# Two conditioned layers of gated FFNs, attention and a gated linear recurrence

A Trainium2 kernel in Tile, and a series of changes to it. Each change is traced through the code, then its result is given.

The kernel first records its work as a list of ops in `Program`, each with an engine, a cost, and the buffers it reads and writes; `pr.schedule()` then orders the list and each `o.fn()` emits its instructions in that order. Weights arrive by DMA in `raw` buffers, are split into a rounded half `h` by the scalar engine and a remainder `lo` by the vector engine, and are multiplied in three passes into PSUM banks. In `ffn`, gate and up tiles fill `ys`, some tiles in pairs by `quarters` with a later `turn()` that transposes them, and `chunk(c)` multiplies two entries of `ys` by the down weights. The `hook` calls slip the modulation loads in between. Order comes from the dependencies that `op` derives from each buffer's `hist` and takes from `after`, and places in a ring are given to the op that first writes a buffer.

## The inputs

The reference program's inputs, by name, type and shape:

~~~text
x: float32 [1, 256, 1024]
c: float32 [1, 1024]
mod_w: float32 [2, 1024, 9216]
mod_b: float32 [2, 9216]
norm_g: float32 [2, 3, 1024]
ffn_w_gu: float32 [2, 2, 1024, 5632]
ffn_w_down: float32 [2, 2, 2816, 1024]
sb_w_qkv: float32 [1, 1024, 3072]
sb_w_o: float32 [1, 1024, 1024]
lru_w_in: float32 [1, 1024, 2560]
lru_conv_w: float32 [1, 4, 1280]
lru_conv_b: float32 [1, 1280]
lru_w_r: float32 [1, 10, 128, 128]
lru_b_r: float32 [1, 1280]
lru_w_i: float32 [1, 10, 128, 128]
lru_b_i: float32 [1, 1280]
lru_lambda: float32 [1, 1280]
lru_w_out: float32 [1, 1280, 1024]
final_norm_g: float32 [1024]
~~~

## The kernel

This version passes the check below. Parts that the changes do not touch are left out, as marked.

~~~python
from contextlib import ExitStack
import concourse.bass as bass
import concourse.tile as tile
from concourse import mybir
from concourse._compat import with_exitstack
F32 = mybir.dt.float32
F32R = mybir.dt.float32r
BF16 = mybir.dt.bfloat16
AF = mybir.ActivationFunctionType
ALU = mybir.AluOpType
PSUM = bass.MemoryType.PSUM
P = 128
T = 256
TX = T + 2
D = 1024
KD = D // P
DFF = 2816
NF = DFF // P
DR = 1280
NR = DR // P
NB = NR // 2
S = 384
EPS = 1e-6
NEG = -1e30
LRU_C = 8.0
MAC = 0.5
CH = 2048
HALF = 1024
SQ = 8
NFIRST = 2
LAT0, RATE0, RATE = 1250.0, 404.0, 360.0
LAT1 = 1250.0
LASTY = 900.0
LATEX = 4
XQ, NXQ = (range(1, 2), range(2, 4), range(4, 5), range(5, KD)), 2
SMALL = {k: (HALF // 2,) * 4 for k in (1, 2, 3, 7)}
EARLY, MID, LATE = 6, 1, 9
AHEAD = {(1, 0): 3}
KICK0, COPIED, PLAIN = (1, 4), (7,), 2
HXPAD, HKPAD, ARPAD = 112, 16, 104
SKIP = 1
PAIRS, OPENED, KICKED = {1: (9, 16), 3: (9, 14, 19)}, {1: (2, 4, 11, 18, 21), 3: (2, 4, 11, 16)}, {}
AWAY, JOIN, TURN = {1: 5, 3: 5}, {1: {4: 1, 6: 1, 8: 1, 12: 1, 18: 1, 20: 1}, 2: {5: 1, 8: 1, 10: 1, 13: 1, 15: 1, 18: 1, 20: 1}, 3: {5: 1, 8: 1, 11: 1, 13: 1, 16: 1, 18: 1}}, {1: (21,)}
HURRY = 15e3
WIDE = (4, 0)
PUTS = ((0, 0, 2, "SP"), (0, 2, 3, "SP"), (0, 5, 3, "ACT"), (1, 0, 3, "SP"), (1, 3, 3, "ACT"), (1, 6, 2, "SP"))
CR = 8
SCORES = 1450.0
VALUES = 1400.0
OFF_NG = 0
OFF_MB = OFF_NG + 6 * KD
OFF_FG = OFF_MB + 2 * 9 * KD
OFF_CW = OFF_FG + KD
OFF_CB = OFF_CW + 4 * NR
OFF_BR = OFF_CB + NR
OFF_BI = OFF_BR + NR
OFF_LAM = OFF_BI + NR
NPAR = OFF_LAM + NR
NP0 = OFF_MB + 3 * KD
TABLES = {
    "silu": "silu_and_others",
    "sqrt": "sqrt_and_others",
    "lnexp": "natural_log_exp_and_others",
    "sig": "sigmoid_and_others",
    "exp": "exp_and_others",
    "gelu": "gelu_apprx_tanh_and_others",
}
TABLE_NS = 1283.0
CELL = P
LOOK, MARGIN, RULE = 6, 500.0, 6e4
class Space:
    def __init__(self, name, cells, view, prev=()):
        self.name, self.cells, self.view, self.prev = name, cells, view, prev
        self.queue, self.head, self.live = [], 0, 0
        self.exclusive = False
        self.last = 0.0
        self.free = [0.0] * cells
# ... lines 78 to 87 left out
    def drained(self):
        return self.head == len(self.queue) and self.live == 0
class Buf:
    def __init__(self, space=None, n=1, ap=None, name=""):
        self.space, self.n, self.fixed, self.name = space, n, ap, name
        self.at, self.uses, self.hist, self.all, self.users = None, 0, {}, [], []
    def __call__(self):
        return self.fixed if self.fixed is not None else self.space.view(self.at, self.n)
class Half:
    def __init__(self, buf, j):
        self.buf, self.j = buf, j
    def __call__(self):
        return self.buf.space.half(self.buf.at + self.j)
class Set(Buf):
    def __call__(self):
        return self.space.view(self.at, self.n)[:, 16:]
class Moving(Buf):
    def __call__(self):
        return self.space.moving(self.at)
# ... lines 107 to 109 left out
LAT = {"PE": 230.0, "ACT": 210.0, "DVE": 170.0, "DMA": 3500.0, "POOL": 200.0}
START = {"PE": 1170.0, "DVE": 2840.0, "ACT": 1960.0, "DMA": 1640.0}
SAME = {"PE": 0.0, "ACT": 140.0, "DVE": 60.0, "DMA": 0.0, "POOL": 100.0}
class Program:
    def __init__(self):
        self.ops, self.loads = [], {}
        self.pe = 0.0
    def op(self, eng, cost, fn, r=(), w=(), after=(), table=None, lat=None):
        o = Op()
        o.eng, o.cost, o.fn, o.table, o.lat = eng, cost, fn, table, lat
        o.deps, o.succ, o.allocs, o.seq = {}, [], [], len(self.ops)
        o.nominal = self.pe if eng == "PE" else None
        if eng == "PE":
            self.pe += cost
            self.last_pe = o
        bufs = set()
        for acc, write in ((r, False), (w, True)):
            for b in acc:
                b, part = b if isinstance(b, tuple) else (b.buf, b.j) if isinstance(b, Half) else (b, None)
                bufs.add(b)
                if write and b.space is not None and not b.hist:
                    o.allocs.append(b)
                    b.space.queue.append(b)
                parts = list(b.hist) if part is None else [part, None]
                for q in parts:
                    h = b.hist.get(q)
                    if h is None:
                        continue
                    if h[0] is not None:
                        o.deps[h[0]] = True
                    if write:
                        for x in h[1]:
                            o.deps.setdefault(x, False)
                if write:
                    if part is None:
                        b.hist = {None: [o, []]}
                    else:
                        b.hist[part] = [o, []]
                else:
                    b.hist.setdefault(part, [None, []])[1].append(o)
        for x in after:
            o.deps.setdefault(x, False)
        o.deps.pop(o, None)
        for b in bufs:
            b.uses += 1
            b.users.append(o)
            if b.space is not None and b.space.exclusive:
                for x in b.all:
                    if x.eng != eng:
                        o.deps[x] = True
                b.all.append(o)
        o.bufs = bufs
        self.ops.append(o)
        return o
    @staticmethod
    def lag(a, b, data):
        if a.eng == b.eng:
            return SAME[a.eng] if data else 0.0
        return (a.lat or LAT[a.eng]) if data else 100.0
# ... lines 169 to 341 left out
def pieces(k):
    return SMALL.get(k, (HALF, HALF))
def starts(k):
    return [sum(pieces(k)[:i]) for i in range(len(pieces(k)))]
def first_order():
    yield "x", 0, 0, 4 * T
    yield "x", 4, 0, 4 * T + NP0
    for k in range(KD):
        yield "m1", k, 0, D
        yield "m0", k, 0, D
        for a, n in zip(starts(k), pieces(k)):
            yield "gu", k, a, n
def c_act(n, psum=False, ptr=0):
    return (51.0 if psum else 93.0) + 0.8333 * n + 93.0 * ptr
def c_dve(n):
    return 68.0 + 1.042 * n
def c_mm(n, passes=3):
    return (432.0 if passes == 4 else 114.0 * passes) * max(n, 256) / 256
def c_dma(n, rate=RATE):
    return n * P * 4 / rate + 20.0
@with_exitstack
def trunk(ctx, tc, first_in, cb, par, modw, gu, wdn, qk, wv, wo, win, wri, wout, out):
# ... lines 364 to 371 left out
    const = ctx.enter_context(tc.tile_pool(name="const", bufs=1))
    psum = ctx.enter_context(tc.tile_pool(name="ps", bufs=1, space=PSUM))
    def f32(ap):
        return ap.bitcast(F32)
    def ring(name, n, cols, dt=F32, pl=const, pitch=0):
        if pitch:
            whole = pl.tile([P, n * pitch], dt, tag=name, name=name)
            tiles = [whole[:, i * pitch : i * pitch + cols] for i in range(n)]
        else:
            tiles = [pl.tile([P, cols], dt, tag=f"{name}{i}", name=f"{name}{i}") for i in range(n)]
        return Space(name, n, lambda at, _: tiles[at]), tiles
# ... lines 383 to 386 left out
    def weights(name, odd):
        w = HALF + 32
        whole = const.tile([P, 7 * w + 64 * odd], F32R, tag=name, name=name)
        space = Space(name, 7, None)
        def view(at, moves):
            o = at * w + 32 * ((at + odd + moves) % 2)
            return whole[:, o : o + HALF]
        def both(at, n):
            if n == 1:
                return view(at, 0)
            o = at * w + 32 * ((at + odd) % 2)
            step = w + 32 * ((at + 1 + odd) % 2) - 32 * ((at + odd) % 2)
            return whole[:, o : o + 2 * step].rearrange("p (j n) -> p j n", j=2)[:, :, :HALF]
# ... lines 400 to 402 left out
    const.tile([P, HXPAD], F32, tag="pad0", name="pad0")
    hxr, _ = ring("hx", 20, TX, F32R, pitch=320)
    const.tile([P, HKPAD], F32, tag="pad2", name="pad2")
# ... lines 406 to 422 left out
        def view(which):
            def v(at, n):
                enter(k)
                return phase["tiles"][which][:, at * CELL : (at + n) * CELL]
            return v
# ... lines 428 to 431 left out
    def enter(k):
# ... lines 433 to 438 left out
        pl = st.enter_context(tc.tile_pool(name=f"ph{k}", bufs=1, reuse_waits="tile"))
        tiles = []
        for n, c, dt in zip("rf", phases[k]["size"], phases[k]["dts"]):
            tiles.append(pl.tile([P, c * CELL], dt, name=f"arena{n}{k}") if c else None)
        phase.update(tiles=tiles, stack=st, now=k)
    def fixed(name, cols, dt=F32):
        return const.tile([P, cols], dt, tag=name, name=name)
# ... lines 446 to 477 left out
    def col(off, n=1):
        return pars()[:, off : off + n]
# ... lines 480 to 484 left out
    gbias = Buf(ap=fixed("gbias", KD))
    shr = {(l, q): Buf(ap=fixed(f"sh{l}{q}", 2 * KD, F32R)) for l in range(2) for q in range(3) if l or q}
    fixed("pad1", ARPAD)
    def dma(dst, src, n, w, after=(), lat=None, rate=RATE):
        return pr.op("DMA", c_dma(n, rate), lambda: sp.dma_start(dst(), src), w=w, after=after, lat=lat)
    def act_dma(dst, src, r, w, lat=2600.0):
        return pr.op("ACT", 60.0, lambda: act.dma_start(dst(), src() if callable(src) else src), r, w, lat=lat)
    def A(o, i, f, n, r, w, table=None, psum=False, ptr=0, after=(), **kw):
        def fn():
            act.activation(o(), i(), f, **{k: (v() if callable(v) else v) for k, v in kw.items()})
        return pr.op("ACT", c_act(n, psum, ptr), fn, r, w, after, table)
    def V(fn, n, r, w, cost=None, ptr=0, after=()):
        return pr.op("DVE", cost or c_dve(n) + 62.0 * ptr, fn, r, w, after)
    def load(src, n, name, chain=None, sizes=None, plain=0, homes=(), behind=(), kind=Buf, wide=False):
        homes = list(homes)
        raw = Buf(rawr, name=f"raw_{name}")
        part = None
        if chain is None:
            dma(lambda: raw()[:, :n], src, n, [raw])
        res = []
        if wide and n == CH and not sizes and not homes:
            if chain is not None:
                chain(lambda: raw()[:, :n], src, n, [raw])
            h, lo = Buf(whr, 2, name=f"wh_{name}"), Buf(wlr, 2, name=f"wl_{name}")
            own = ()
            for j in range(2):
                own = [pr.op("ACT", c_act(HALF), lambda j=j: act.activation(Half(h, j)(), raw()[:, j * HALF : (j + 1) * HALF], AF.Copy),
                             [raw], [(h, j)], own)]
            V(lambda: dve.tensor_tensor(lo(), raw().rearrange("p (j n) -> p j n", j=2), f32(h()), ALU.subtract), CH, [raw, h], [lo])
            return [(Half(h, j), Half(lo, j)) for j in range(2)]
        sizes = sizes or [min(n - a, HALF) for a in range(0, n, HALF)]
        for j, m in enumerate(sizes):
            a = sum(sizes[:j])
            if chain is not None:
                part = a
                chain(lambda a=a, m=m: raw()[:, a : a + m], src[j] if isinstance(src, list) else src[:, a : a + m], m, [(raw, a)])
            if len(res) < plain:
                res.append((raw, part))
                continue
            h, lo = (Set(homes.pop(0), 9) if homes else kind(ring_, name=f"{w}_{name}")
                     for ring_, w in ((whr, "wh"), (wlr, "wl")))
            def fh(h=h, a=a, m=m):
                act.activation(h()[:, :m], raw()[:, a : a + m], AF.Copy)
            def fl(h=h, lo=lo, a=a, m=m):
                dve.tensor_tensor(lo()[:, :m], raw()[:, a : a + m], f32(h()[:, :m]), ALU.subtract)
            pr.op("ACT", c_act(m), fh, [(raw, part)], [h], behind if res else ())
            V(fl, m, [(raw, part), h], [lo])
            res.append((h, lo))
        return res
    class Acc:
        def __init__(self, name):
            self.b = Buf(banks, name=name)
            self.started = False
        def group(self, part, o, w, wc, xs, xc, stop, parts=(None,), passes=(0, 1, 2), m=None):
            b = self.b
            start = not self.started
# ... lines 541 to 543 left out
            def fn():
                seq = ((wh, xh), (wh, xl), (wl, xh))
                for n, i in enumerate(passes):
                    u, v = seq[i]
                    c = slice(0, m if i == 1 else None)
                    pe.matmul(o(b())[:, c], wc(u()), xc(v())[:, c], start=start and n == 0,
                              stop=stop and n == len(passes) - 1, skip_group_check=True)
            n = xs_n[0]
            ws = [wh] * (passes != (2,)) + [wl] * (2 in passes)
            rd = ws + [(xh, q) for q in parts if passes != (1,)] + [(xl, q) for q in parts[:1] if 1 in passes]
            if not start:
                rd.append((b, "start"))
            wr = [(b, part)] + ([(b, "start")] if start else [])
            return pr.op("PE", c_mm(n, len(passes)), fn, rd, wr)
    xs_n = [T]
    def group32(acc, part, o, w, wc, x32, xc, n, stop):
        b = acc.b
        start = not acc.started
        acc.started = True
        pr.op("PE", c_mm(n, 4), lambda: pe.matmul(o(b()), wc(w()), xc(x32()), start=start, stop=stop, skip_group_check=True),
              [w, x32] + ([] if start else [(b, "start")]), [(b, part)] + ([(b, "start")] if start else []))
    def group(acc, part, o, w, wc, xs, xc, n, stop, parts=(None,), passes=(0, 1, 2), m=None):
        xs_n[0] = n
        return acc.group(part, o, w, wc, xs, xc, stop, parts, passes, m)
    def mod_tile(l, s, w, t, after=(), lat=None, rate=RATE, home=None, behind=(), hurry=None):
        m = mraw[l, s, w]
        raw = home or Buf(modr)
        src = at_[f"m{w}", t, 0] if (l, s) == (0, 0) and w < 2 else modw[l, (s * 3 + w) * KD + t]
        load_ = dma(raw, src, D, [raw], after, lat, rate)
        def fn():
            dve.scalar_tensor_tensor(raw(), raw(), 1.0, cact(), ALU.mult, ALU.mult, accum_out=m()[:, t : t + 1])
        v = V(fn, D, [raw, cact] + list(behind), [raw, (m, t)])
        if hurry:
            v.nominal = pr.pe + hurry
        return load_
    def mod_final(l, s, w, t0=0, n=KD):
# ... lines 580 to 623 left out
            def fn():
                for i in range(2):
                    pe.matmul(b()[:, :T], none_, y[i](), start=i == 0, stop=i == 1)
# ... lines 627 to 669 left out
    def norm(gen, q):
        for d in range(KD):
            norm_chunk(gen, d, q)
        other_copy(gen)
    def other_copy(gen, after=()):
        h2, l2 = hkick[gen] = copies(*hcur[gen][0], after)
    def copies(hi, lo, after=()):
        h2, l2 = Buf(hkr), Buf(hkr)
        A(h2, lambda: f32(hi()[:, :T]), AF.Copy, T, [hi], [h2], after=after)
        V(lambda: dve.tensor_copy(l2(), f32(lo()[:, :T])), T, [lo, h2], [l2])
        return h2, l2
    def down(l, s, nxt, srcs, ys, nlast, hook=None, post=None, n32=0, kicks=(0,), turns=False, parts=False):
        accs = [Acc(f"acc_{l}_{s}_{i}") for i in range(5)]
        place = [(accs[d // 2], d % 2) for d in range(7)] + [(accs[4], 0)]
# ... lines 684 to 700 left out
                def fn(w=w):
                    dve.scalar_tensor_tensor(x[d]()[:, w], acc.b()[:, j * T + w.start : j * T + w.stop], gate()[:, d : d + 1],
                                             x[d]()[:, w], ALU.mult, ALU.add)
# ... lines 704 to 755 left out
    def kick_op(acc, j, key=None):
        b = acc.b
        pr.op("PE", 130.0, lambda: pe.matmul(b()[:, j * T : j * T + 64], zero[:, :P], ident[:, :64], start=False, stop=False,
                                             skip_group_check=True), [(b, "start")], [(b, j if key is None else key)])
# ... lines 760 to 771 left out
        def evict(i, g):
            b, t, c = accs[i][g].b, Buf(tr), Buf(bcr)
            V(lambda: dve.tensor_scalar(c()[:, :1], b()[:, T : T + 1], b()[:, T + 1 : TX], scale[g], ALU.add, ALU.mult), 1, [b], [c],
              ptr=1, after=[lows[gen]])
            V(lambda: dve.scalar_tensor_tensor(t(), b()[:, :T], scale[g], q(), ALU.mult, ALU.mult), T, [b, q], [t],
              after=[lows[gen]])
            return t, c, lambda: c()[:, :1]
# ... lines 779 to 781 left out
    def swiglu_tile(acc, y):
        b = acc.b
        sg, a = Buf(sgr), Buf(ar)
        A(sg, lambda: b()[:, :T], AF.Silu, T, [(b, (0, 0))], [sg], table="silu", psum=True)
        V(lambda: dve.tensor_tensor(a(), b()[:, T:], sg(), ALU.mult), T, [(b, (1, 0)), sg], [a])
        split(y, a, T)
    def split(y, a, n):
        A(y[0], a, AF.Copy, n, [a], [y[0]])
        V(lambda: dve.tensor_tensor(y[1](), a(), f32(y[0]()), ALU.subtract), n, [a, y[0]], [y[1]])
    def token_sums(R, gen):
        H = T // 2
        s0, s1 = Buf(modr), Buf(modr)
        def block(i, j):
            return full[gen]()[:, j * 4 * T : (j + 1) * 4 * T].rearrange("p (k t) -> p k t", k=4)[:, :, i * H : (i + 1) * H]
# ... lines 796 to 801 left out
        def raw(i):
            return (s0, s1)[i // 2]()[:, (i % 2) * 4 * H : (i % 2 + 1) * 4 * H]
        def view(i):
            return raw(i).rearrange("p (k t) -> p k t", k=4)
# ... lines 806 to 810 left out
        for i, (u, m, v, rd) in enumerate(steps):
            V(lambda i=i, u=u, m=m, v=v: dve.scalar_tensor_tensor(view(i), u(), m, v(), ALU.mult, ALU.subtract), 4 * H, rd,
              [((s0, s1)[i // 2], i % 2)])
        for i in (2, 1, 0, 3):
            hi, lo = res[i] = Buf(R, 4, name=f"sh{i}"), Buf(R, 4, name=f"sl{i}")
            rd = [((s0, s1)[i // 2], i % 2)]
            A(hi, lambda i=i: raw(i), AF.Copy, 4 * H, rd, [hi])
            V(lambda i=i, hi=hi, lo=lo: dve.tensor_tensor(lo(), raw(i), f32(hi()), ALU.subtract), 4 * H, rd + [hi], [lo])
        h = hcur[gen]
        def own(i, j):
            return lambda k: (*h[k + 4 * j], slice(i * H, (i + 1) * H))
        def summed(i):
            return lambda k: (*res[i], slice(k * H, (k + 1) * H))
        return own(0, 0), own(0, 1), summed(3), own(1, 1), summed(0), summed(1), summed(2)
    def quarters(j, f, F, gen, sums, eye, ys):
        a, b = raws = [Buf(rawr, name=f"raw_p{f + i}") for i in range(2)]
# ... lines 827 to 829 left out
        def of(u):
            t, o = u
            return lambda: t()[:, o : o + D]
        def total(u, v):
            t = Buf(modr, name=f"t{f}")
            V(lambda: dve.tensor_tensor(t(), of(u)(), of(v)(), ALU.add), D, [u[0], v[0]], [t])
            return t, 0
        def halves(u, first=False):
            res = []
            t, o = u
            for c, n in ((0, T), (T, T), (2 * T, 2 * T)) if first else ((0, D),):
                h, lo = (Buf(hxr), Buf(hxr)) if n == T else (Moving(whr, name=f"wh_p{f}"), Moving(wlr, name=f"wl_p{f}"))
                e = 0 if n == T else c
                def fh(h=h, c=c, n=n, e=e):
                    act.activation(h()[:, e : e + n], t()[:, o + c : o + c + n], AF.Copy)
                def fl(h=h, lo=lo, c=c, n=n, e=e):
                    dve.tensor_tensor(lo()[:, e : e + n], t()[:, o + c : o + c + n], f32(h()[:, e : e + n]), ALU.subtract)
                pr.op("ACT", c_act(n), fh, [t], [h])
                V(fl, n, [t, h], [lo])
                res += [(h, lo, e + i * T) for i in range(n // T)]
# ... lines 850 to 852 left out
        w[6] = halves(t3)
        t1 = total(b11, b12)
        t2 = total(b22, t1)
        w[5] = halves(t2)
        w[1] = halves(b21)
        w[4] = halves(t1)
        t4 = total(b21, t2)
        w[3] = halves(t4)
        w[2] = halves(b22)
        def product(i, acc, start):
            for k in range(4):
                xh, xl, c = sums[i](k)
                wh, wl, o = w[i][k]
                def fn(k=k, xh=xh, xl=xl, c=c, wh=wh, wl=wl, o=o):
                    for n, (u, v) in enumerate(((xh, wh), (xh, wl), (xl, wh))):
                        pe.matmul(acc()[:, :T], u()[:, c], v()[:, o : o + T], start=start and k == n == 0, stop=k == 3 and n == 2,
                                  skip_group_check=True)
                pr.op("PE", c_mm(T), fn, [wh, wl, xh, xl] + ([] if start and k == 0 else [acc]), [acc])
        def kept(acc, ring=hpr):
            t = Buf(ring, name=f"p{f}")
            A(t, lambda: acc()[:, :T], AF.Copy, T, [acc], [t], psum=True)
            return t
        def added(t, acc, ring):
            o = Buf(ring, name=f"c{f}")
            V(lambda: dve.tensor_tensor(o()[:, -T:], acc()[:, :T], t(), ALU.add), T, [acc, t], [o])
            return o
        def gated(g, u, us):
            sg = Buf(sgr)
            A(sg, lambda: g()[:, -T:], AF.Silu, T, [g], [sg], table="silu")
            V(lambda: dve.scalar_tensor_tensor(g()[:, -T:], u()[:, us], -1.0, sg(), ALU.mult, ALU.mult), T, [u, sg], [g])
            return g
        m, n, c = (Buf(banks, name=f"{x}{f}") for x in "mnc")
        product(0, m, True)
        p1 = kept(m)
        product(6, n, True)
        p7 = kept(n)
        product(5, m, False)
        u2 = kept(m)
        product(1, c, True)
        c11 = added(p1, c, tr)
        product(4, m, False)
        c22 = added(p7, kept(m, sqr), ssqr)
        product(3, n, False)
        c21 = added(u2, n, xbr)
        product(2, m, False)
        rows = gated(c11, m, slice(0, T)), gated(c21, c22, slice(0, T))
        def turn():
            t = Buf(banks, name=f"t{f}")
            for i in range(2):
                for h in range(2):
                    o = i * T + h * P
                    pr.op("PE", 110.0, lambda i=i, h=h, o=o: pe.transpose(t()[:, o : o + P], rows[h]()[:, -T:][:, i * P : (i + 1) * P],
                                                                          eye()),
                          [rows[h], eye], [(t, (i, h))])
            for i in range(2):
                y, src, rd = ys[i], (lambda i=i: t()[:, i * T : (i + 1) * T]), [(t, (i, 0)), (t, (i, 1))]
                A(y[0], src, AF.Copy, T, rd, [y[0]], psum=True)
                V(lambda y=y, src=src: dve.tensor_tensor(y[1](), src(), f32(y[0]()), ALU.subtract), T, rd + [y[0]], [y[1]])
        return turn
    def ffn(l, s, nxt, hook):
        j = 2 * l + (s == 2)
        if j == 0:
            rows, F = new_phase(88, 30, (F32, F32))
        else:
            R, F = new_phase(*(101, 17) if j in PAIRS else (2 * NF * 2 + AHEAD.get((l, s), 0) * 9, 0))
            if j in PAIRS:
                full[l, s] = Buf(F, 16, name="whole")
            ahead[l, s] = [R] * AHEAD.get((l, s), 0)
        ys = []
        def tile_out():
            ys.append((Buf(R, 2), Buf(R, 2)))
            return ys[-1]
        if j == 0:
            f0 = SQ
            accs = [Acc(f"g0_{f}") for f in range(SQ)]
            first_loads(F)
            q = rstd((0, 0))
            gb, goff, boff = gbias, OFF_NG, OFF_MB
            def early(k, w):
                if k == KD:
                    return
                last[:] = [mod_tile(0, 0, w, k, last, LAT0 if k < 3 + w else LAT1, RATE0, Buf(rows, 8), [gbias] if k == w == 0 else [hcur[0, 0][1][1]] if (k, w) == (2, 1) else [])]
                m, f = mraw[0, 0, w], mfin[0, 0, w]
                mk, fk = (lambda: m()[:, k : k + 1]), (lambda: f()[:, k : k + 1])
# ... lines 937 to 941 left out
            def plain_group(acc, g, raw, part, c0):
                b, start = acc.b, g == 0
                acc.started = True
                pr.op("PE", c_mm(T, 4), lambda: pe.matmul(b()[:, g * T : (g + 1) * T], raw()[:, c0 : c0 + P], h0(),
                                                          start=start, stop=False, skip_group_check=True),
                      [(raw, part), h0] + ([] if start else [(b, "start")]),
                      [(b, (g, 0))] + ([(b, "start")] if start else []))
            xq, xq_parts = Buf(F, 14, name="xq"), XQ
            def normed(ks, after=()):
                d0, n = ks[0], len(ks)
                pr.op("DVE", c_dve(n * T), lambda: dve.tensor_tensor(
                    (xq()[:, (d0 - 1) * T : (d0 - 1 + n) * T]).rearrange("p (d t) -> p d t", d=n),
                    xall[:, d0 * T : (d0 + n) * T].rearrange("p (d t) -> p d t", d=n),
                    q().unsqueeze(1).to_broadcast([P, n, T]), ALU.mult), [x[d] for d in ks] + [q], [(xq, d0)], after)
            def first_chunk(k):
                part = [ks[0] for ks in xq_parts if k in ks][0]
# ... lines 958 to 968 left out
            for k in range(KD):
# ... lines 970 to 978 left out
                def chain(dst, src, n, w):
                    chained(dst, src, n, w, RATE0, LAT0 if k < 3 else LAT1)
                    done[0] += n
                    if done[0] % HALF == 0:
                        for w in ((2 - done[0] // HALF,) if k < 5 else (1, 0) if done[0] == HALF else ()):
                            early(k + 1, w)
                plain = PLAIN if k == 0 else 0
# ... lines 986 to 989 left out
                other = copies(*hcur[0, 0][k]) if k in COPIED else None
                work = [(f, g, (0, 1, 2)) for f in range(SQ) for g in range(2)]
                if k:
                    work[:LATEX] = [(f, g, v) for v in ((0, 2), (1,)) for f, g, _ in work[:LATEX]]
# ... lines 994 to 1003 left out
                    if k in KICK0 and f == g == 0 and passes != (1,):
                        kick_op(accs[f], 0, (0, 0))
            chained(lambda: pars()[:, NP0:], par, NPAR - NP0, [(pars, 1)])
            R, _ = new_phase(2 * NF * 2, 0)
            for f in range(SQ):
                swiglu_tile(accs[f], tile_out())
            other_copy((0, 0), [pr.last_pe])
        else:
            f0 = NFIRST
            def first_out(g, gr, gc, u, ur, uc):
                sg, a = Buf(sgr), Buf(ar)
                A(sg, g, AF.Silu, T, [g, gr], [sg], table="silu", ptr=1, bias=gc)
                V(lambda: dve.scalar_tensor_tensor(a(), u(), uc(), sg(), ALU.add, ALU.mult), T, [u, ur, sg], [a], ptr=1)
                split(tile_out(), a, T)
            for (g, gr, gc), (u, ur, uc) in up_first((l, s), [load(gu[j, f], CH, f"gu_{j}_{f}") for f in range(f0)]):
                first_out(g, gr, gc, u, ur, uc)
        opened = (f0 + 1,) if j == 0 else OPENED.get(j, (f0, f0 + 2))
        pairs = PAIRS.get(j, ())
        if pairs:
            sums = token_sums(R, (l, s))
            eye = Buf(F, 1, name="eye")
            A(eye, lambda: ident, AF.Copy, P, [], [eye], after=[lows[l, s]])
        turn, join, pos = None, dict(JOIN.get(j, ())), f0
        chunk, tail = down(l, s, nxt, [wdn[j, :, 2 * c : 2 * c + 2, :].rearrange("p k d -> p (k d)") for c in range(NF // 2)],
                           lambda k: (ys[k], slice(0, T)), 2, kicks=tuple(c - NF for c in KICKED.get(j, ()) if c >= NF), parts=True)
        c = 0
        for f in range(f0, NF):
            if f - 1 in pairs:
                continue
            if pairs and f == AWAY.get(j):
                away.append(F)
            hook(pos)
            if turn is not None and f in TURN.get(j, ()):
                turn()
                turn = None
            if f in pairs:
                before, turn = turn, quarters(j, f, F, (l, s), sums, eye, [tile_out(), tile_out()])
                if before is not None:
                    before()
                pos += 2
            else:
                acc = Acc(f"g_{j}_{f}")
                up(acc, load(gu[j, f], CH, f"gu_{j}_{f}", chained if j == 0 and f == f0 else None, wide=WIDE[0] <= f - f0), (l, s),
                   f in opened, zeros=f in KICKED.get(j, ()))
                swiglu_tile(acc, tile_out())
                pos += 1
            for _ in range(join.get(f, 0)):
                hook(pos)
                chunk(c)
                c += 1
                pos += 1
        if turn is not None:
            turn()
        away.clear()
        while c < NF // 2:
            if c < NF // 2 - 2 - SKIP:
                hook(pos)
            chunk(c)
            c += 1
            pos += 1
        tail()
    def attention(l, s, nxt, hook):
        R, F = new_phase(50, 68)
        A(lam, lambda: col(OFF_LAM, NR), AF.Abs, NR, [pars], [lam], after=[pr.last_pe])
        A(lam, lam, AF.Exp, NR, [lam], [lam], table="lnexp", scale=-1.0)
        A(lam, lam, AF.Ln, NR, [lam], [lam], table="lnexp", bias=1.0)
        V(lambda: dve.tensor_scalar(nlam(), col(OFF_LAM, NR), -1.0, 0.0, ALU.mult, ALU.max), NR, [pars], [nlam])
        V(lambda: dve.tensor_tensor(lam(), lam(), nlam(), ALU.add), NR, [lam, nlam], [lam])
        V(lambda: dve.tensor_scalar(nsp(), lam(), -LRU_C, None, ALU.mult), NR, [lam], [nsp])
        V(lambda: dve.tensor_scalar(psp(), lam(), LRU_C, None, ALU.mult), NR, [lam], [psp])
        vs, qs, zs, ws_, os_, firsts = {}, {}, {}, {}, {}, []
        def v_load(fp):
            raw = Buf(rawr, name=f"raw_v{fp}")
            dma(raw, wv[fp], CH, [raw])
            parts = []
            for a, m, o in ((0, T, 0), (T, HALF - T, T), (HALF, HALF, 0)):
                h, lo = (Buf(hxr), Buf(hxr)) if a == 0 else (Moving(whr, name=f"wh_v{fp}"), Moving(wlr, name=f"wl_v{fp}"))
                def fh(h=h, a=a, m=m, o=o):
                    act.activation(h()[:, o : o + m], raw()[:, a : a + m], AF.Copy)
                def fl(h=h, lo=lo, a=a, m=m, o=o):
                    dve.tensor_tensor(lo()[:, o : o + m], raw()[:, a : a + m], f32(h()[:, o : o + m]), ALU.subtract)
                pr.op("ACT", c_act(m), fh, [raw], [h])
                V(fl, m, [raw, h], [lo])
                parts.append((h, lo))
            vs[fp] = (Acc(f"v{fp}"), [parts[0]] + [parts[1]] * 3 + [parts[2]] * 4)
        def v_mm(fp):
            acc, w = vs[fp]
            b = acc.b
            for k in range(KD):
                for tb in range(2):
# ... lines 1094 to 1098 left out
                    def fn(start=start, k=k, tb=tb, hh=hh, hl=hl, wh=wh, wl=wl, c0=c0, b=b):
                        o = b()[:, tb * T : (tb + 1) * T]
                        for n, (u, v) in enumerate(((hh, wh), (hh, wl), (hl, wh))):
                            pe.matmul(o, u()[:, tb * P : (tb + 1) * P], v()[:, c0 : c0 + 256], start=start and n == 0,
                                      stop=k == KD - 1 and n == 2, skip_group_check=True)
                    pr.op("PE", c_mm(T), fn, [wh, wl, hh, hl] + ([] if start else [(b, "start")]),
                          [(b, tb)] + ([(b, "start")] if start else []))
        def v_out(fp):
            acc, _ = vs[fp]
            b = acc.b
            y = vs[fp] = Buf(F, 4, name=f"v{fp}")
            A(y, b, AF.Copy, 512, [(b, 0), (b, 1)], [y], psum=True)
        def q_load(f):
            return load(qk[f], CH, f"qk{f}")
# ... lines 1113 to 1117 left out
            def put(g, src, rd, **kw):
                cols = slice(g * T, (g + 1) * T)
                A(lambda: y()[:, cols], src, AF.Identity, T, rd, [(y, g)], **kw)
# ... lines 1121 to 1132 left out
        BL = (slice(0, 2 * T), slice(2 * T, 2 * S))
        NC = (2 * T, T)
        def blk(ap, i):
            return ap[:, BL[i]]
        def first(ap):
            return ap.rearrange("p (e t) -> p e t", e=2)[:, :, :P]
        def second(ap):
            return ap.rearrange("p (e t) -> p e t", e=2)[:, :, P:]
# ... lines 1141 to 1160 left out
                    def masked(b=b, i=i):
                        o = first(b()) if i == 0 else b()[:, :T].rearrange("p (f t) -> p f t", f=2)
                        dve.tensor_tensor(o, o, mask.unsqueeze(1).to_broadcast([P, 2, P]), ALU.min)
# ... lines 1164 to 1214 left out
        def v_proj(fp):
            if fp:
                v_load(fp)
            v_mm(fp)
            v_out(fp)
        def q(f):
            hook(f)
            q_proj(f)
# ... lines 1223 to 1249 left out
        def tail(c):
            if c == 1:
                values(3)
        down(l, s, nxt, [wo[:, 2 * c : 2 * c + 2, :].rearrange("p k d -> p (k d)") for c in range(4)],
             lambda k: os_[k], 2, lambda c: hook(8 + c), tail, kicks=())
    def rglru(l, s, nxt):
        N32 = 0
        KEEP, TAPACT, SQACT = 2, False, (4,)
        R, F = new_phase(8 * (NB - N32), 86 - 4 * KEEP)
        xc, rr, th, gt, sig, wg, firsts = {}, {}, {}, {}, [], {}, []
        def of(t, n):
            return t[n // 2], n % 2, slice((n % 2) * T, (n % 2 + 1) * T)
# ... lines 1262 to 1281 left out
                def fn(tap=tap, back=back, z=z):
                    u = c()[:, e * T + z : (e + 1) * T]
                    dve.scalar_tensor_tensor(u, src(back, T - z), col(OFF_CW + tap * NR + n), u, ALU.mult, ALU.add)
# ... lines 1285 to 1317 left out
                def evict(e, xb):
                    t, rd, c = ts[e]
                    A(lambda: xb()[:, 4:], t, AF.Identity, T, [t, rd], [xb], ptr=1, bias=c)
# ... lines 1321 to 1396 left out
    def final():
# ... lines 1398 to 1414 left out
        def put(h, d0, n, queue):
# ... lines 1416 to 1424 left out
            if m < n:
                puts.append(V(lambda: dve.scalar_tensor_tensor(f(KD - 1, 1), x[KD - 1]()[:, w], col(OFF_FG + KD - 1), q()[:, w],
                                                               ALU.mult, ALU.mult),
                              H, [(x[KD - 1], h), pars, (q, h)], [(o, (h, KD - 1))], ptr=1, after=puts[-1:]))
            rd = [(o, (h, d)) for d in ([d0] if m else []) + ([KD - 1] if m < n else [])]
# ... lines 1430 to 1435 left out
    last = []
    def chained(dst, src, n, w, rate=RATE, lat=LAT0):
        last[:] = [dma(dst, src, n, w, last, lat, rate)]
    spare = Buf(banks)
    def warm(n, after=()):
        def fn():
            for _ in range(n):
                pe.matmul(spare()[:, :T], zero[:, :P], zero, start=True, stop=True, skip_group_check=True)
        pr.op("PE", n * 109.0, fn, [], [spare], after)
    def first_loads(F):
        c, b = Buf(modr), [Buf(banks), Buf(banks)]
        act_dma(lambda: c()[P - CR :, : D // CR], cb.rearrange("o (r n) -> (o r) n", r=CR), [], [c], 300.0)
        def cond(h, after=()):
            cs = slice(h * 512, (h + 1) * 512)
            A(lambda: cact()[:, cs], b[h], AF.Silu, 512, [b[h]], [(cact, h)], table="silu", psum=True, after=after)
        warm(EARLY)
        cw = D // CR
        for h in range(2):
            def fn(h=h):
                for r in range(h * CR // 2, (h + 1) * CR // 2):
                    o, u = r * cw - h * 512, P - CR + r
                    pe.matmul(b[h]()[:, o : o + cw], unit[:, u : u + 1].to_broadcast([P, P]), c()[:, :cw], start=o == 0,
                              stop=True, skip_group_check=True)
            pr.op("PE", 1870.0, fn, [c], [b[h]])
        warm(MID, [pr.last_pe])
        sq = [Buf(F, 8), Buf(F, 8)]
# ... lines 1462 to 1466 left out
        def on_act(h, i):
            q, d = sq[h], 4 * h + i
            tiles[d] = (q, slice(i * T, (i + 1) * T), i)
            return A(lambda: q()[:, i * T : (i + 1) * T], x[d], AF.Square, T, [x[d]], [(q, i)])
        def on_dve(h, i):
            q, d = sq[h], 4 * h + i
            for e in range(2):
                tiles[d + e] = (q, slice((i + e) * T, (i + e + 1) * T), "V")
            V(lambda: dve.tensor_tensor(q()[:, i * T : (i + 2) * T], xall[:, d * T : (d + 2) * T], xall[:, d * T : (d + 2) * T],
                                        ALU.mult), 2 * T, x[d : d + 2], [(q, "V")])
        on_dve(0, 2)
        on_act(0, 0)
        cond(0, [on_act(0, 1)])
        p, one = Buf(F, 4), Buf(F, 2)
        V(lambda: dve.tensor_tensor(p(), sq[0]()[:, : 2 * T], sq[0]()[:, 2 * T :], ALU.add), 2 * T,
          [(sq[0], "V"), (sq[0], 0), (sq[0], 1)], [p])
        fold = V(lambda: dve.tensor_tensor(one(), p()[:, :T], p()[:, T:], ALU.add), T, [p], [one])
        on_dve(1, 0)
        on_act(1, 2)
        cond(1, [on_act(1, 3)])
        two = Buf(F, 2)
        V(lambda: dve.tensor_tensor(two(), sq[1]()[:, :T], sq[1]()[:, T : 2 * T], ALU.add), T, [(sq[1], "V")], [two])
        pairs = [tiles[6], (one, slice(0, T), None), tiles[7], (two, slice(0, T), None)]
        ssq[0, 0] = tuple(pairs)
        pr.op("DVE", 80.0, lambda: dve.scalar_tensor_tensor(gbias(), col(OFF_MB + KD, KD), 1.0, col(OFF_NG, KD), ALU.add,
                                                            ALU.mult), [(pars, 0)], [gbias], [fold])
    parts = [(0, 0, 2), (0, 1, 1), (0, 1, 0), (0, 1, 2), (0, 2, 1), (0, 2, 0), (0, 2, 2)]
    parts += [(1, i, w) for i in range(3) for w in (1, 0, 2)]
    todo = [(key, t) for key in parts for t in range(KD)]
    rate = {0: (1.85, SQ, 28), 1: (1.25, 0, 8), 2: (1.0, 0, 28), 3: (1.72, 0, 28), 4: (0.4, 6, 30)}
    due = {0: 28, 1: 48, 2: 72, 3: len(todo) - KD, 4: len(todo)}
    def hook(ph):
        r, lo, hi = rate[ph]
        done = [0.0]
        def fn(pos):
            if pos < lo:
                return
            done[0] += (r if not isinstance(r, tuple) else r[pos >= NF]) * (pos - done[1] if len(done) > 1 else 1)
            done[1:] = [pos]
            while len(todo) > (0 if ph == 4 else KD) and (done[0] >= 1.0 or (pos >= hi and len(parts) * KD - len(todo) < due[ph])):
                done[0] -= 1.0
                key, t = todo.pop(0)
                mod_tile(*key, t, after=[pr.last_pe], home=Buf(away[0], KD) if away else None, hurry=HURRY if ph == 3 else None)
                if t == KD - 1:
                    mod_final(*key)
        return fn
    ahead, away = {}, []
    ffn(0, 0, (0, 1), hook(0))
    attention(0, 1, (0, 2), hook(1))
    ffn(0, 2, (1, 0), hook(2))
    ffn(1, 0, (1, 1), hook(3))
    rglru(1, 1, (1, 2))
    ffn(1, 2, "end", hook(4))
    assert not todo
    final()
    order = pr.schedule()
    for o in order:
        for t in pr.loads.get(o, []):
            act.preload_act_table_set(TABLES[t])
        o.fn()
    phase["stack"].close()
def _layout(i):
    import numpy as np
    def cols(v):
        return np.asarray(v).reshape(-1, P).T
# ... lines 1532 to 1539 left out
    a["modw"] = c(i["mod_w"].transpose(0, 2, 1)).reshape(2, 9 * KD, P, D)
    gu = i["ffn_w_gu"].reshape(4, KD, P, 2, NF, P)
    g0 = gu[0, :, :, :, :SQ].transpose(0, 1, 3, 2, 4).reshape(KD, P, CH)
    src = {"x": lambda k: xT[:, k * T :], "gu": lambda k: g0[k], "m0": lambda k: a["modw"][0, k],
           "m1": lambda k: a["modw"][0, KD + k]}
    a["first_in"] = np.concatenate([src[what](k)[:, o : o + n].reshape(-1) for what, k, o, n in first_order()])
    a["gu"] = c(gu.transpose(0, 4, 2, 1, 3, 5)).reshape(4, NF, P, CH)
    for j, f in [(j, f) for j, fs in PAIRS.items() for f in fs]:
        for h in range(2):
            a["gu"][j, f + h] = np.concatenate([
                gu[j, 4 * k : 4 * k + 4, :, g, f : f + 2].transpose(1, 0, 2, 3).reshape(P, D)
                for k, g in (((0, 0), (1, 0)), ((1, 1), (0, 1)))[h]], axis=1)
    a["wdn"] = c(i["ffn_w_down"].reshape(4, NF, P, D).transpose(0, 2, 1, 3))
    w = i["sb_w_qkv"].reshape(KD, P, 3, 8, P)
    a["qk"] = c(w[:, :, :2].transpose(3, 1, 0, 2, 4)).reshape(8, P, CH)
# ... lines 1555 to 1562 left out
_INS = ["first_in", "cb", "par", "modw", "gu", "wdn", "qk", "wv", "wo", "win", "wri", "wout"]
def kernel(**inputs):
# ... lines 1565 to 1570 left out
    for name in _INS:
        a = laid[name]
        arrays[f"in_{name}"] = a
        args.append(nc.dram_tensor(f"in_{name}", a.shape, mybir.dt.from_np(a.dtype), kind="ExternalInput").ap())
    args.append(nc.dram_tensor("out_0", (P, 2, KD, T // 2), F32, kind="ExternalOutput").ap())
# ... lines 1576 to 1581 left out
~~~

## The check

Each version is built for the chip and then run in the instruction-level simulator with its race detector on. The run must end, and the outputs must be finite and agree with the reference within bounds. A version can fail by a data race (a PSUM bank conflict among them), a semaphore race, a deadlock, NaN or inf, wrong values, a read of memory that it has not written, or a refusal by the build. The simulator fills memory that was never written with NaN and refuses most reads of bytes that still belong to an earlier tile. Tile gives a tile its slot at its first write; tiles of one tag take their slots in the order in which the code first writes them, while other ready work may be reordered; a deadlock over slots is found when the kernel is built.

## Change 1, to the kernel above

~~~diff
--- before.py
+++ after.py
@@ -39,8 +39,8 @@
 KICK0, COPIED, PLAIN = (1, 4), (7,), 2
 HXPAD, HKPAD, ARPAD = 112, 16, 104
 SKIP = 1
-PAIRS, OPENED, KICKED = {1: (9, 16), 3: (9, 14, 19)}, {1: (2, 4, 11, 18, 21), 3: (2, 4, 11, 16)}, {}
-AWAY, JOIN, TURN = {1: 5, 3: 5}, {1: {4: 1, 6: 1, 8: 1, 12: 1, 18: 1, 20: 1}, 2: {5: 1, 8: 1, 10: 1, 13: 1, 15: 1, 18: 1, 20: 1}, 3: {5: 1, 8: 1, 11: 1, 13: 1, 16: 1, 18: 1}}, {1: (21,)}
+PAIRS, OPENED, KICKED = {1: (9, 16), 3: (9, 14, 19)}, {1: (2, 4, 11, 18), 3: (2, 4, 11, 16)}, {}
+AWAY, JOIN = {1: 5, 3: 5}, {1: {4: 1, 6: 1, 8: 1, 12: 1, 18: 1, 20: 1}, 2: {5: 1, 8: 1, 10: 1, 13: 1, 15: 1, 18: 1, 20: 1}, 3: {5: 1, 8: 1, 11: 1, 13: 1, 16: 1, 18: 1, 21: 1}}
 HURRY = 15e3
 WIDE = (4, 0)
 PUTS = ((0, 0, 2, "SP"), (0, 2, 3, "SP"), (0, 5, 3, "ACT"), (1, 0, 3, "SP"), (1, 3, 3, "ACT"), (1, 6, 2, "SP"))
@@ -1025,7 +1025,7 @@
             A(eye, lambda: ident, AF.Copy, P, [], [eye], after=[lows[l, s]])
         turn, join, pos = None, dict(JOIN.get(j, ())), f0
         chunk, tail = down(l, s, nxt, [wdn[j, :, 2 * c : 2 * c + 2, :].rearrange("p k d -> p (k d)") for c in range(NF // 2)],
-                           lambda k: (ys[k], slice(0, T)), 2, kicks=tuple(c - NF for c in KICKED.get(j, ()) if c >= NF), parts=True)
+                           lambda k: (ys[k], slice(0, T)), 2, kicks=(0,) if NF in KICKED.get(j, ()) else (), parts=True)
         c = 0
         for f in range(f0, NF):
             if f - 1 in pairs:
@@ -1033,9 +1033,6 @@
             if pairs and f == AWAY.get(j):
                 away.append(F)
             hook(pos)
-            if turn is not None and f in TURN.get(j, ()):
-                turn()
-                turn = None
             if f in pairs:
                 before, turn = turn, quarters(j, f, F, (l, s), sums, eye, [tile_out(), tile_out()])
                 if before is not None:
~~~

The change removes `TURN`, so the second pair of `j == 1` is transposed after the loop, drops one `OPENED` tile, rewrites the `kicks` argument, and joins one more chunk at `f = 21` for `j == 3`. Two things are to be checked: whether each pair's `turn()` precedes every `chunk` that reads its `ys`, and whether `tr`, `xbr` and `banks` have slots enough while `turn()` waits.

`tile_out()` appends to `ys` in the order of `f`, and `chunk(c)` takes `ys[2c]` and `ys[2c+1]` up to chunk 8; `tail()` takes the last four. For `j == 1` the joins at 4, 6, 8 and 12 read up to `ys[7]`. At `f = 16` `before()` writes `ys[9]` and `ys[10]`; the joins at 18 and 20 read 8 to 11. The turn of pair 16 stands ahead of `while c < NF // 2`, where chunk 8 reads 16 and 17. For `j == 3`, pair 9 turns at 14 and pair 14 at 19; the seven joins end at `ys[13]`, and the last turn precedes `tail()`, which reads `ys[19]`. Every read follows its write.

A waiting pair holds `c11` in `tr` and `c21` in `xbr`. The peak is two of each, when the next `quarters` precedes `before()`, and it is unchanged: after 16, `j == 1` has no pair, and `swiglu_tile` takes `sgr` and `ar`. `m`, `n` and `c` are last read inside `quarters`, so waiting holds no bank.

`KICKED` is empty, so both `kicks` expressions give `()`. For `j == 1`, `up` now gets `False` from `f in opened` at tile 21, as it already does at tiles 19 and 20.

Verdict: it passes the check.

Result: the version passed the check.

## Change 2, on top of change 1

~~~diff
--- before.py
+++ after.py
@@ -40,7 +40,7 @@
 HXPAD, HKPAD, ARPAD = 112, 16, 104
 SKIP = 1
 PAIRS, OPENED, KICKED = {1: (9, 16), 3: (9, 14, 19)}, {1: (2, 4, 11, 18), 3: (2, 4, 11, 16)}, {}
-AWAY, JOIN = {1: 5, 3: 5}, {1: {4: 1, 6: 1, 8: 1, 12: 1, 18: 1, 20: 1}, 2: {5: 1, 8: 1, 10: 1, 13: 1, 15: 1, 18: 1, 20: 1}, 3: {5: 1, 8: 1, 11: 1, 13: 1, 16: 1, 18: 1, 21: 1}}
+AWAY, JOIN = {1: 5, 3: 5}, {1: {5: 1, 8: 1, 11: 1, 14: 1, 16: 1, 19: 1, 21: 1}, 2: {5: 1, 8: 1, 10: 1, 13: 1, 15: 1, 18: 1, 20: 1}, 3: {5: 1, 8: 1, 11: 1, 13: 1, 16: 1, 18: 1, 21: 1}}
 HURRY = 15e3
 WIDE = (4, 0)
 PUTS = ((0, 0, 2, "SP"), (0, 2, 3, "SP"), (0, 5, 3, "ACT"), (1, 0, 3, "SP"), (1, 3, 3, "ACT"), (1, 6, 2, "SP"))
@@ -506,10 +506,9 @@
             if chain is not None:
                 chain(lambda: raw()[:, :n], src, n, [raw])
             h, lo = Buf(whr, 2, name=f"wh_{name}"), Buf(wlr, 2, name=f"wl_{name}")
-            own = ()
             for j in range(2):
-                own = [pr.op("ACT", c_act(HALF), lambda j=j: act.activation(Half(h, j)(), raw()[:, j * HALF : (j + 1) * HALF], AF.Copy),
-                             [raw], [(h, j)], own)]
+                pr.op("ACT", c_act(HALF), lambda j=j: act.activation(Half(h, j)(), raw()[:, j * HALF : (j + 1) * HALF], AF.Copy), [raw],
+                      [(h, j)], behind if j else ())
             V(lambda: dve.tensor_tensor(lo(), raw().rearrange("p (j n) -> p j n", j=2), f32(h()), ALU.subtract), CH, [raw, h], [lo])
             return [(Half(h, j), Half(lo, j)) for j in range(2)]
         sizes = sizes or [min(n - a, HALF) for a in range(0, n, HALF)]
~~~

The change gives `j == 1` seven `JOIN` chunks at new positions and, in the wide path of `load`, replaces the `own` order between the two half copies into `h` with `behind`. Two things are to be checked: whether `h` has its place in `whr` before the copy of its second half is issued, and whether each joined `chunk` follows the writes of its `ys`.

`op` appends a buffer to `o.allocs` only while `not b.hist`, so the copy for `j = 0` alone asks `whr` for the two places of `h`. The copy for `j = 1` writes part 1; its `parts` are `[1, None]`, and `hist` holds only part 0, so no dependency on the first copy arises. `behind` is `()` in the FFN's `load` call. The second copy waits for `raw` alone.

A wide tile has 16 blocks of `P` columns, 16 × 342 = 5472 ns of matmuls, against 2933 ns for its DMA and about 1893 ns for its copies. So `raw` lands while no two adjacent places of `whr` are free, and only the second copy is ready. `Half` resolves `self.buf.at + self.j` after scheduling, so this copy is emitted into a place whose earlier weights still have matmuls to come. All places are one `const.tile`, so nothing refuses it.

The joins are in order: at `f = 16`, `before()` writes `ys[9]` before chunk 4. The overwritten weights, though, give wrong gate and up tiles.

Verdict: it gives wrong values.

Result: the version gave wrong values.

~~~text
output 0 (1, 256, 1024): relative error 7.010e-01 (under 2e-2 is asked for); farthest at (0, 182, 733): -5.175124168395996 for 7.238641262054443
~~~

## Change 3, on top of change 1

~~~diff
--- before.py
+++ after.py
@@ -40,7 +40,7 @@
 HXPAD, HKPAD, ARPAD = 112, 16, 104
 SKIP = 1
 PAIRS, OPENED, KICKED = {1: (9, 16), 3: (9, 14, 19)}, {1: (2, 4, 11, 18), 3: (2, 4, 11, 16)}, {}
-AWAY, JOIN = {1: 5, 3: 5}, {1: {4: 1, 6: 1, 8: 1, 12: 1, 18: 1, 20: 1}, 2: {5: 1, 8: 1, 10: 1, 13: 1, 15: 1, 18: 1, 20: 1}, 3: {5: 1, 8: 1, 11: 1, 13: 1, 16: 1, 18: 1, 21: 1}}
+AWAY, JOIN = {1: 5, 3: 5}, {1: {5: 1, 8: 1, 11: 1, 14: 1, 16: 1, 19: 1, 21: 1}, 2: {5: 1, 8: 1, 10: 1, 13: 1, 15: 1, 18: 1, 20: 1}, 3: {5: 1, 8: 1, 11: 1, 13: 1, 16: 1, 18: 1, 21: 1}}
 HURRY = 15e3
 WIDE = (4, 0)
 PUTS = ((0, 0, 2, "SP"), (0, 2, 3, "SP"), (0, 5, 3, "ACT"), (1, 0, 3, "SP"), (1, 3, 3, "ACT"), (1, 6, 2, "SP"))
@@ -1490,7 +1490,7 @@
     parts = [(0, 0, 2), (0, 1, 1), (0, 1, 0), (0, 1, 2), (0, 2, 1), (0, 2, 0), (0, 2, 2)]
     parts += [(1, i, w) for i in range(3) for w in (1, 0, 2)]
     todo = [(key, t) for key in parts for t in range(KD)]
-    rate = {0: (1.85, SQ, 28), 1: (1.25, 0, 8), 2: (1.0, 0, 28), 3: (1.72, 0, 28), 4: (0.4, 6, 30)}
+    rate = {0: (1.85, SQ, 28), 1: (1.25, 0, 8), 2: (1.0, 0, 28), 3: (1.72, 0, 28), 4: (0.5, 6, 28)}
     due = {0: 28, 1: 48, 2: 72, 3: len(todo) - KD, 4: len(todo)}
     def hook(ph):
         r, lo, hi = rate[ph]
~~~

The change gives `j == 1` seven `JOIN` chunks at new positions and, in the last FFN, raises the `hook` rate to 0.5 and lowers its forcing position to 28. Two things are to be checked: whether each joined `chunk`, the one at `f = 16` included, follows the writes of its `ys`, and whether the earlier `mod_tile` loads find free cells in `F` beside `eye`.

For `j == 1` the joins at 5, 8, 11 and 14 trace chunks 0 to 3, which read `ys[0]` to `ys[7]`, all plain tiles. At `f = 16` the pair branch runs `quarters`, then `before()`, which writes `ys[9]` and `ys[10]`; only then does the `join` loop trace chunk 4, which reads 8 and 9. Chunks 5 and 6, at 19 and 21, read 10 to 13. The turn of pair 16 follows the loop and precedes chunk 8. Each chunk follows its writes. The one remaining call is `hook(29)`, past position 28, so `due[2]` is still enforced.

In the last FFN `away.append(F)` comes at `f = 5`. `hook(6)` adds 0.5 and `hook(7)` starts the first load; the eighth starts at position 21, as 0.5 × 16 = 8, so `todo`, which held `KD` entries, is empty. `F` has 17 cells. `whole` takes 16 and is read by `token_sums`, traced before the loop. `eye` takes one, and wherever it lies, one side of it has at least 8 adjacent cells. Each home needs 8 and is free after its own vector op, so the loads always advance.

Verdict: it passes the check.

Result: the version passed the check.
